# A change to a kernel

A Trainium2 kernel in raw Bass. Each change is traced through the code before it is run; then its result is given, and at the end why.

## The inputs

From the reference program:

~~~python
D_MODEL = 1024
BATCH = 1
SEQ = 1024
DEPTH = 1
D_MIX = D_MODEL
ATTN_WIDTH = D_MIX // 2
CONV_WIDTH = D_MIX - ATTN_WIDTH
DV = 128
N_ATTN_HEADS = ATTN_WIDTH // DV
DK = DV // 2
ROT_DIM = DK // 4
ROPE_THETA = 500000.0
Q_COLS = N_ATTN_HEADS * 2 * DK
K_COLS = N_ATTN_HEADS * 2 * DK
V_COLS = N_ATTN_HEADS * DV
IN_COLS = Q_COLS + K_COLS + V_COLS + 3 * CONV_WIDTH
CONV_K = 3
Q_BLOCK = 128
NORM_EPS = 1e-6
N_GROUPS = 4
EXPERTS_PER_GROUP = 8
N_EXPERTS = N_GROUPS * EXPERTS_PER_GROUP
TOP_K = 2
D_FF_EXPERT = D_MODEL // 2
MOE_BLOCK = 256
kernel_name = "hymba_diffattn_shortconv_hiermoe"
_drawn_inputs = setup_inputs
def setup_inputs(seed: int = 0) -> dict:
    key = jax.random.key(seed)
    ks = jax.random.split(key, 24)
    f32 = jnp.float32
    def nrm(k, shape, scale):
        return jax.random.normal(k, shape, f32) * scale
    def gain(k, shape):
        return 1.0 + 0.02 * jax.random.normal(k, shape, f32)
    x = jax.random.normal(ks[0], (BATCH, SEQ, D_MODEL), f32)
    offsets = jax.random.randint(ks[1], (BATCH, 1), 0, 1024, dtype=jnp.int32)
    positions = (offsets + jnp.arange(SEQ, dtype=jnp.int32)[None, :]).astype(jnp.int32)
    return {
        "x": x,
        "positions": positions,
        "attn_norm_gain": gain(ks[2], (DEPTH, D_MODEL)),
        "w_in": nrm(ks[3], (DEPTH, D_MODEL, IN_COLS), D_MODEL ** -0.5),
        "q_norm_gain": gain(ks[4], (DEPTH, DK)),
        "k_norm_gain": gain(ks[5], (DEPTH, DK)),
        "lambda_q1": nrm(ks[6], (DEPTH, DK), 0.1),
        "lambda_k1": nrm(ks[7], (DEPTH, DK), 0.1),
        "lambda_q2": nrm(ks[8], (DEPTH, DK), 0.1),
        "lambda_k2": nrm(ks[9], (DEPTH, DK), 0.1),
        "subln_gain": gain(ks[10], (DEPTH, DV)),
        "conv_w": nrm(ks[11], (DEPTH, CONV_K, CONV_WIDTH), CONV_K ** -0.5),
        "conv_out_gain": gain(ks[12], (DEPTH, CONV_WIDTH)),
        "w_out": nrm(ks[13], (DEPTH, D_MIX, D_MODEL), D_MIX ** -0.5),
        "ffn_norm_gain": gain(ks[14], (DEPTH, D_MODEL)),
        "w_group_router": nrm(ks[15], (DEPTH, D_MODEL, N_GROUPS), D_MODEL ** -0.5),
        "w_expert_router": nrm(ks[16], (DEPTH, N_GROUPS, D_MODEL, EXPERTS_PER_GROUP), D_MODEL ** -0.5),
        "w_gate": nrm(ks[17], (DEPTH, N_EXPERTS, D_MODEL, D_FF_EXPERT), D_MODEL ** -0.5),
        "w_up": nrm(ks[18], (DEPTH, N_EXPERTS, D_MODEL, D_FF_EXPERT), D_MODEL ** -0.5),
        "w_down": nrm(ks[19], (DEPTH, N_EXPERTS, D_FF_EXPERT, D_MODEL), D_FF_EXPERT ** -0.5),
    }
def setup_inputs(seed=0):
    import zlib
    import numpy as np
    out = dict(_drawn_inputs(seed))
    spreads = {}
    factors = {'q_norm_gain': 3.172,
     'k_norm_gain': 3.496,
     'lambda_q1': 2.882,
     'lambda_k2': 6.07,
     'subln_gain': 11.991,
     'conv_out_gain': 10.747,
     'ffn_norm_gain': 6.108}
    for name, (base, spread) in spreads.items():
        noise = np.random.default_rng([zlib.crc32(name.encode()), seed]).standard_normal(out[name].shape)
        drawn = base * np.exp(spread * noise) if base else spread * noise
        out[name] = __import__('jax').numpy.asarray(drawn.astype(out[name].dtype))
    for name, factor in factors.items():
        out[name] = (out[name] * factor).astype(out[name].dtype)
    return out
~~~

## The kernel

This version passes the check below. Parts that the changes do not touch are left out, as marked.

~~~python
from contextlib import ExitStack
import concourse.bass as bass
from concourse import mybir
F32 = mybir.dt.float32
F32R = mybir.dt.float32r
BF16 = mybir.dt.bfloat16
U32 = mybir.dt.uint32
I32 = mybir.dt.int32
ALU = mybir.AluOpType
ACT = mybir.ActivationFunctionType
AX = mybir.AxisListType
P = 128
T = 1024
D = 1024
# ... lines 15 to 31 left out
E = GROUPS * PER_GROUP
FF = 512
FC = FF // P
# ... lines 35 to 38 left out
SLOTS = 96
# ... lines 40 to 44 left out
RING = 15
HI = 4
# ... lines 47 to 74 left out
def layer_kernel(nc, x, positions, attn_norm_gain, w_in, q_norm_gain, k_norm_gain, lambda_q1,
# ... lines 76 to 78 left out
    with ctx:
# ... lines 80 to 85 left out
        ps = ctx.enter_context(nc.psum_tensor("banks", [P, 8, 512], F32))
# ... lines 87 to 184 left out
        hid = [at(f"hid{b}", 180 + 2 * b, [SLOTS, FC, P]) for b in range(2)]
        hidT_hi = [at(f"hidT_hi{b}", 184 + 1.5 * b, [P, FC, SLOTS], F32R) for b in range(2)]
        hidT_lo = [at(f"hidT_lo{b}", 187 + 1.5 * b, [P, FC, SLOTS], F32R) for b in range(2)]
        silu = at("silu", 190, [SLOTS, FF])
        y_sb = [at(f"y_sb{b}", 192 + 4 * b, [SLOTS, D]) for b in range(2)]
# ... lines 190 to 192 left out
        spare_hT = at("spare_hT", 171, [P, FC, SLOTS])
# ... lines 194 to 226 left out
        def load_part(eng, e, q, buffer, done):
# ... lines 228 to 231 left out
            else:
                rows_of = w_down[0, bass.ds(e, 1)].rearrange("a (p c) n -> p (a c) n", c=FC)
# ... lines 234 to 241 left out
        s.ps, s.ident, s.ident_b, s.causal_b, s.before_b, s.ones_b = ps, ident, ident_b, causal_b, before_b, ones_b
# ... lines 243 to 274 left out
        s.w_spare, s.y_sb, s.hidT_hi, s.rT_hi, s.silu = w_spare, y_sb, hidT_hi, rT_hi, silu
        s.hidT_lo, s.rT_lo, s.hid, s.spare_xT = hidT_lo, rT_lo, hid, spare_xT
# ... lines 277 to 280 left out
def front(nc, sem, s, later, spare):
    ps = s.ps
# ... lines 283 to 449 left out
    with nc.Block() as block:
# ... lines 451 to 675 left out
        def _(act):
# ... lines 677 to 681 left out
            def round_x(t):
                act.wait_ge(xn_turned, t + 1)
                act.copy(tile_of(s.xT_hi, t).rearrange("p (a c) q -> p a c q", a=2),
# ... lines 685 to 701 left out
            def take_projection(p):
# ... lines 703 to 708 left out
                act.copy(v_of(t, h), ps[:, p % 2, 256:384]).then_inc(v_copied, 1)
            def round_k(p):
                h, t = head_tile(p)
                act.wait_ge(k_turned, p + 1)
                act.copy(k_of(t, h), ps[:, 6 + p % 2, 0:256].rearrange("p (m q) -> p m q", m=2)).then_inc(k_hi_ready, 1)
            def copy_c(n):
# ... lines 715 to 718 left out
                act.copy(s.c_sb[:], ps[:, 2 + n % 2, :]).then_inc(c_copied, 1)
            def round_qt(g):
                act.wait_ge(q_turned, g + 1)
                act.copy(s.qt_hi[g % 2][:], ps[:, 5, 256:512].rearrange("p (m q) -> p m q", m=2)).then_inc(qt_hi_ready, 1)
# ... lines 723 to 728 left out
            def copy_maps(g, part):
# ... lines 730 to 734 left out
                act.copy(s.mapsT[:, 4 * part:4 * part + n, :], ps[:, 4, 0:n * P].rearrange("p (k q) -> p k q", q=P)).then_inc(
# ... lines 736 to 749 left out
            def round_mc(i):
# ... lines 751 to 754 left out
                act.copy(s.mc_hi[:], s.mixC[:, :, t * P:(t + 1) * P]).then_inc(mc_hi_ready, 1)
# ... lines 756 to 771 left out
            def copy_hnT(i, part):
# ... lines 773 to 775 left out
                act.copy(s.hnT[:, 4 * part:4 * part + 4, :], ps[:, h_bank(i, part), :].rearrange("p (c q) -> p c q", q=P)).then_inc(hnT_copied, 1)
# ... lines 777 to 793 left out
            def split_hi(i):
                act.wait_ge(s.loaded[i], s.landed(i))
                act.copy(s.w_hi[i][:], s.raw[i][:]).then_inc(s.hi_ready, 1)
# ... lines 797 to 839 left out
            for g in range(SLOTS_2):
# ... lines 841 to 863 left out
                for k in chunks_at(g):
                    act.wait_ge(wo_in[0], 16)
                    act.copy(s.wo_hi[:, wo_at(k), :], s.wo_raw[:, wo_at(k), :]).then_inc(wo_hi_ready, 1)
# ... lines 867 to 1261 left out
        def _(pe):
# ... lines 1263 to 1270 left out
            def project(p):
                h, t = head_tile(p)
                hi, lo = tile_of(s.xT_hi, t), tile_of(s.xT_lo, t)
# ... lines 1274 to 1278 left out
                for c in range(KC):
                    if t == 0:
                        pe.wait_ge(q_lo_ready, KC * h + c + 1)
                    pe.matmul(o, hi[:, c, :], s.q_hi[:, c, :], start=(c == 0), stop=False)
                    pe.matmul(o, hi[:, c, :], s.q_lo[:, c, :], start=False, stop=False)
                    ins = pe.matmul(o, lo[:, c, :], s.q_hi[:, c, :], start=False, stop=(c == KC - 1))
# ... lines 1285 to 1390 left out
            def multiply_out(i, q):
# ... lines 1392 to 1410 left out
                for k in range(4):
# ... lines 1412 to 1414 left out
                    hi = s.mc_hi[:, k, :] if q < 2 else s.ma_hi[i % 2][:, k, :]
                    lo = s.mc_lo[:, k, :] if q < 2 else s.ma_lo[i % 2][:, k, :]
                    pe.matmul(o, hi, s.wo_hi[:, kk, cols], start=(q < 2 and k == 0), stop=False)
                    pe.matmul(o, hi, s.wo_lo[:, kk, cols], start=False, stop=False)
                    ins = pe.matmul(o, lo, s.wo_hi[:, kk, cols], start=False, stop=(q >= 2 and k == 3))
# ... lines 1420 to 1574 left out
    x.entry = place(s.at, large, "entry_s", [P, TOP_K * NT, 2, SPARE])
    x.in_slot = place(s.at, large, "in_slot_s", [P, TOP_K * NT, SLOTS])
    x.passed = place(s.at, large, "passed", [P, SPARE, E])
    x.which = place(s.at, large, "which", [P, TOP_K * NT, E])
    x.beyond = place(s.at, large, "beyond", [P, TOP_K * NT, MORE])
    return x
def spare_count(dve, do, s, x):
    mul, add = ALU.mult, ALU.add
    row = lambda a, k, m: a.unsqueeze(1).to_broadcast([P, k, m])
    col = lambda a, k, m: a.unsqueeze(2).to_broadcast([P, k, m])
    do(dve.tensor_tensor(x.over[:], col(s.cnt[:], E, MORE), row(s.full[:], E, MORE), ALU.is_gt))
    do(dve.reduce_sum(x.extra[:], x.over[:], axis=AX.X))
    do(dve.memset(x.ones_e[:], 1.0))
    do(dve.tensor_tensor_scan(x.ends[:], x.ones_e[:], x.extra[:], 0.0, mul, add))
    do(dve.tensor_copy(s.spare_n[:], x.ends[:, E - 1:E]))
def spare_places(dve, do, s, x):
    mul, add, sub = ALU.mult, ALU.add, ALU.subtract
    row = lambda a, k, m: a.unsqueeze(1).to_broadcast([P, k, m])
    col = lambda a, k, m: a.unsqueeze(2).to_broadcast([P, k, m])
    do(dve.tensor_tensor(x.starts[:], x.ends[:], x.extra[:], sub))
    do(dve.tensor_tensor(x.passed[:], row(x.ends[:], SPARE, E), col(s.iota_b[:], SPARE, E), ALU.is_le))
    do(dve.reduce_sum(x.spare_f[:], x.passed[:], axis=AX.X))
    do(dve.tensor_scalar(s.spare_e[:], x.spare_f[:], E - 1.0, None, ALU.min))
def spare_choices(dve, do, s, x):
    n = TOP_K * NT
    mul, add = ALU.mult, ALU.add
    flat = lambda a: a.rearrange("p k t -> p (k t)")
    row = lambda a, k, m: a.unsqueeze(1).to_broadcast([P, k, m])
    col = lambda a, k, m: a.unsqueeze(2).to_broadcast([P, k, m])
    do(dve.tensor_tensor(x.which[:], s.hot[:].rearrange("p k t e -> p (k t) e"), row(x.starts[:], n, E), mul))
    do(dve.reduce_sum(x.first[:], x.which[:], axis=AX.X))
    do(dve.tensor_tensor(x.beyond[:], col(flat(s.slot[:]), n, MORE), row(s.full[:], n, MORE), ALU.is_ge))
    do(dve.reduce_sum(x.nth[:], x.beyond[:], axis=AX.X))
    do(dve.scalar_tensor_tensor(flat(s.slot[:]), x.nth[:], -float(SLOTS), flat(s.slot[:]), mul, add))
    do(dve.tensor_scalar(x.later[:], x.nth[:], 1.0, None, ALU.min))
    do(dve.tensor_tensor(x.first[:], x.first[:], x.nth[:], add))
    do(dve.tensor_tensor(x.first[:], x.first[:], x.later[:], mul))
    do(dve.tensor_scalar(x.first[:], x.first[:], -1.0, None, add))
def spare_parts(dve, do, s, x):
    n = TOP_K * NT
    eq, mul = ALU.is_equal, ALU.mult
    flat = lambda a: a.rearrange("p k t -> p (k t)")
    col = lambda a, k, m: a.unsqueeze(2).to_broadcast([P, k, m])
    do(dve.tensor_tensor(x.in_slot[:], col(flat(s.slot[:]), n, SLOTS), s.iota_r[:].unsqueeze(1).to_broadcast([P, n, SLOTS]), eq))
    do(dve.tensor_tensor(x.in_block[:], col(x.first[:], n, SPARE), s.iota_b[:].unsqueeze(1).to_broadcast([P, n, SPARE]), eq))
    for k in range(TOP_K):
        part = slice(k * NT, (k + 1) * NT)
        do(dve.tensor_tensor(x.entry[:, part, 0, :], x.in_block[:, part, :], col(s.tok[:], NT, SPARE), mul))
    do(dve.tensor_tensor(x.entry[:, :, 1, :], x.in_block[:], col(flat(s.weight[:]), n, SPARE), mul))
def spare_columns(dve, do, s, x):
    do(dve.tensor_copy(x.table_f[:], s.ps[0:SLOTS, 3, 0:2 * SPARE].rearrange("p (a b) -> p a b", a=2)))
    do(dve.tensor_scalar(s.table_i[:, E:], x.table_f[:, 0, :], float(NO_TOKEN), None, ALU.add))
    do(dve.tensor_copy(s.table_w[:, E:], x.table_f[:, 1, :]))
def experts(nc, sem, s):
    ps = s.ps
    rows_in = s.rows_in
    scattered = sem("scattered")
    rows_turned = [sem(f"rows_turned{n}") for n in range(2)]
    rT_hi_ready = sem("rT_hi_ready")
    rT_lo_ready = sem("rT_lo_ready")
    silu_ready = sem("silu_ready")
    hid_ready = sem("hid_ready")
    hid_turned = sem("hid_turned")
    hT_hi_ready = sem("hT_hi_ready")
    hT_lo_ready = sem("hT_lo_ready")
    y_ready = sem("y_ready")
    spare_steps = sem("spare_steps")
    spare_counted = sem("spare_counted")
    sp_tab = spare_rooms(s)
    AHEAD = 2
    SPARE_TURN, SPARE_STEPS = 6, 5
    def tile_of(t, p):
        return PLACE.get((t, p) if p < 4 else (t - 1, p))
    def half(n):
        return slice(n * KC // 2, (n + 1) * KC // 2)
    def rows_bank(e, n):
        return 5 if e == 0 and n == 1 else 4
    def turned_rows(e, n):
        return ps[:, rows_bank(e, n), :].rearrange("p (c q) -> p c q", q=P)[:, :, 0:SLOTS]
    def turned_hid():
# ... lines 1655 to 1660 stand in the diff
            s.load_tile(sp, i)
    def gpsimd(pool):
        last_row = pool.to_reg(T - 1)
        def gather(e):
            pool.wait_ge(rows_turned[1], e - 1)
            pool.indirect_dma_start(
                out=s.rows[e % 2][:].rearrange("p c q -> p (c q)"), out_offset=None, in_=s.xn2_rows,
                in_offset=bass.IndirectOffsetOnAxis(ap=s.table_i[:, e:e + 1], axis=0),
                bounds_check=last_row, oob_is_err=False).then_inc(rows_in[e % 2], 16)
        def scatter(e):
            pool.wait_ge(y_ready, e + 1 if e < E - 1 else e + 2)
            if e >= 1:
                pool.wait_ge(scattered, e * 16)
            pool.indirect_dma_start(
                out=s.out_rows, out_offset=bass.IndirectOffsetOnAxis(ap=s.table_i[:, e:e + 1], axis=0),
                in_=s.y_sb[e % 2][:], in_offset=None, bounds_check=last_row, oob_is_err=False,
                compute_op=ALU.add).then_inc(scattered, 16)
        for e in range(E):
            if e + 2 < E:
                gather(e + 2)
            if e >= 2:
                scatter(e - 2)
        for e in range(E - 2, E):
            scatter(e)
    def scalar(act):
        def split_hi(i):
            if i >= HI:
                act.wait_ge(s.loaded[i % RING], s.landed(i))
                act.wait_ge(s.used, i - HI + 1)
                act.copy(s.w_hi[i % HI][:], s.raw[i % RING][:]).then_inc(s.hi_ready, 1)
        def round_rows(e, n):
            act.wait_ge(rows_turned[n], e + 1)
            act.copy(s.rT_hi[e % 2][:, half(n), :], turned_rows(e, n)).then_inc(rT_hi_ready, 1)
        def activate(e):
            act.wait_ge(s.used, PLACE[e, 2] + 1)
            act.activation(s.silu[:], ps[0:SLOTS, gate_banks(e), :], ACT.Silu).then_inc(silu_ready, 1)
        def round_hid(e):
            act.wait_ge(hid_turned, e + 1)
            act.copy(s.hidT_hi[e % 2][:], turned_hid()).then_inc(hT_hi_ready, 1)
        def copy_y(e):
            act.wait_ge(s.used, PLACE[e, 5] + 1)
            if e >= 2:
                act.wait_ge(scattered, (e - 1) * 16)
            act.copy(s.y_sb[e % 2][:].rearrange("p (a n) -> p a n", a=2), ps[0:SLOTS, 2:4, :]).then_inc(y_ready, 1)
        round_rows(0, 0)
        round_rows(0, 1)
        for t in range(E):
            for p in range(6):
                i = tile_of(t, p)
                if i is not None:
                    split_hi(i)
                if p == 0 and 1 <= t:
                    round_rows(t, 1)
                    activate(t - 1)
                if p == 3 and t + 1 < E:
                    round_rows(t + 1, 0)
                if p == 2 and t >= 2:
                    copy_y(t - 2)
                if p == 3 and 1 <= t:
                    round_hid(t - 1)
        split_hi(tile_of(E, 4))
        activate(E - 1)
        split_hi(tile_of(E, 5))
        round_hid(E - 1)
# ... lines 1725 to 1731 stand in the diff
            if i >= AHEAD:
                dve.wait_ge(s.hi_ready, i + 1)
                dve.tensor_tensor(s.w_lo[i % RING][:], s.raw[i % RING][:], s.w_hi[i % HI][:].bitcast(F32),
                                  ALU.subtract).then_inc(s.lo_ready, 1)
        def low_rows(e, n):
            dve.wait_ge(rT_hi_ready, 2 * e + n + 1)
            dve.tensor_tensor(s.rT_lo[e % 2][:, half(n), :], turned_rows(e, n), s.rT_hi[e % 2][:, half(n), :].bitcast(F32),
                              ALU.subtract).then_inc(rT_lo_ready, 1)
        def hidden(e):
            dve.wait_ge(silu_ready, e + 1)
            dve.wait_ge(s.used, PLACE[e, 3] + 1)
            dve.scalar_tensor_tensor(s.hid[e % 2][:].rearrange("s c p -> s p c"),
                                     s.silu[:].rearrange("s (p c) -> s p c", c=FC), s.table_w[:, e:e + 1],
                                     ps[0:SLOTS, gate_banks(e) + 1, :].rearrange("s (p c) -> s p c", c=FC),
                                     ALU.mult, ALU.mult).then_inc(hid_ready, 1)
        def low_hid(e):
            dve.wait_ge(hT_hi_ready, e + 1)
            dve.tensor_tensor(s.hidT_lo[e % 2][:], turned_hid(), s.hidT_hi[e % 2][:].bitcast(F32),
                              ALU.subtract).then_inc(hT_lo_ready, 1)
        for t in range(E):
            for p in range(6):
                i = tile_of(t, p)
                if t == 0 and p == 0:
                    low_rows(0, 0)
                    low_rows(0, 1)
                if i is not None:
                    split_lo(i)
                if p == 0 and 1 <= t < E:
                    low_rows(t, 1)
                if p == 1 and 1 <= t <= E:
                    hidden(t - 1)
                if p == 3 and t + 1 < E:
                    low_rows(t + 1, 0)
                if p == 3 and 1 <= t <= E:
                    low_hid(t - 1)
# ... lines 1767 to 1779 stand in the diff
                pe.wait_ge(rows_in[e % 2], (e // 2 + 1) * 16)
            if e >= 1:
                pe.wait_ge(rT_lo_ready, 2 * e + n)
            for c in range(KC // 2):
                ins = pe.transpose(ps[:, rows_bank(e, n), c * P:c * P + SLOTS], s.rows[e % 2][:, n * KC // 2 + c, :], s.ident[0:SLOTS, 0:SLOTS])
            ins.then_inc(rows_turned[n], 1)
        def turn_hid(e):
            pe.wait_ge(hid_ready, e + 1)
            pe.wait_ge(rT_lo_ready, 2)
            if e >= 1:
                pe.wait_ge(hT_lo_ready, e)
            for c in range(FC):
                ins = pe.transpose(ps[:, 5, c * P:c * P + SLOTS], s.hid[e % 2][:, c, :], s.ident[0:SLOTS, 0:SLOTS])
            ins.then_inc(hid_turned, 1)
        def gate_up(e, q):
            i = PLACE[e, q]
            if q == 0:
                pe.wait_ge(rT_lo_ready, 2 * e + 1)
            if q == 2:
                pe.wait_ge(rT_lo_ready, 2 * e + 2)
            pe.wait_ge(s.lo_ready, i + 1)
            hi = s.w_hi[i % HI][:].rearrange("p (c n) -> p c n", c=4)
            lo = s.w_lo[i % RING][:].rearrange("p (c n) -> p c n", c=4)
            o = ps[0:SLOTS, gate_banks(e) + q % 2, :]
            for c4 in range(4):
                c = 4 * (q // 2) + c4
                pe.matmul(o, s.rT_hi[e % 2][:, c, :], hi[:, c4, :], start=(c == 0), stop=False)
                pe.matmul(o, s.rT_hi[e % 2][:, c, :], lo[:, c4, :], start=False, stop=False)
                ins = pe.matmul(o, s.rT_lo[e % 2][:, c, :], hi[:, c4, :], start=False, stop=(c == KC - 1))
            ins.then_inc(s.used, 1)
        def down(e, q):
# ... lines 1811 to 1817 stand in the diff
            lo = s.w_lo[i % RING][:].rearrange("p (c n) -> p c n", c=2)
# ... lines 1819 to 1829 stand in the diff
        for t in range(E + 1):
            if t < E:
                gate_up(t, 0)
            if t + 1 < E:
                turn_rows(t + 1, 0)
            if t < E:
                gate_up(t, 1)
            if 1 <= t < E:
                turn_hid(t - 1)
            if t < E:
                gate_up(t, 2)
                gate_up(t, 3)
            if t + 1 < E:
                turn_rows(t + 1, 1)
            if t >= 1:
                down(t - 1, 4)
                if t == E - 1:
                    turn_hid(t)
                down(t - 1, 5)
    x = sp_tab
    x.scattered, x.y_ready, x.counted = scattered, y_ready, spare_counted
    x.steps, x.steps_done = spare_steps, SPARE_STEPS
    x.sync, x.gpsimd, x.scalar, x.vector, x.tensor = sync, gpsimd, scalar, vector, tensor
    return x
def spare_blocks(nc, sem, s, x):
    ps = s.ps
    spare_idx = sem("spare_idx")
    spare_rows = sem("spare_rows")
    spare_loaded = [sem(f"spare_loaded{k}") for k in range(3)]
    spare_turned = sem("spare_turned")
    spare_xT_ready = sem("spare_xT_ready")
    spare_gated = sem("spare_gated")
    spare_silu = sem("spare_silu")
    spare_hid = sem("spare_hid")
    spare_hid_turned = sem("spare_hid_turned")
    spare_hT_ready = sem("spare_hT_ready")
    spare_down = sem("spare_down")
    spare_y = sem("spare_y")
    spare_waited = sem("spare_waited")
    spare_known = sem("spare_known")
    def each(eng, body, first=None):
        eng.wait_ge(x.counted, 1)
        n = eng.value_load(s.spare_n[0:1, 0:1], min_val=0, max_val=SPARE)
        with eng.If(n > 0):
            if first is not None:
                first()
            with eng.Fori(0, SPARE) as i:
                with eng.If(n > i):
                    body(i)
            eng.nop()
        eng.nop()
    def before_done(eng, i):
        eng.wait_ge(x.scattered, i * 16 + E * 16)
    def sync(sp):
        def body(i):
            before_done(sp, i)
            e = sp.value_load(s.spare_e[0:1, bass.ds(i, 1)], min_val=0, max_val=E - 1)
            for q in range(6):
                s.load_part(sp, e, q, s.raw[q], spare_loaded[q // 2])
        def known():
            sp.wait_ge(spare_known, 1)
        each(sp, body, known)
    def gpsimd(pool):
        last_row = pool.to_reg(T - 1)
        def body(i):
            pool.wait_ge(spare_idx, i * 2 + 1)
            pool.sem_inc(spare_waited, 1)
            pool.indirect_dma_start(
                out=s.rows[0][:].rearrange("p c q -> p (c q)"), out_offset=None, in_=s.xn2_rows,
                in_offset=bass.IndirectOffsetOnAxis(ap=s.idx_spare[:, 0:1], axis=0),
                bounds_check=last_row, oob_is_err=False).then_inc(spare_rows, 16)
            pool.wait_ge(spare_y, i + 1)
            pool.sem_inc(spare_waited, 1)
            pool.indirect_dma_start(
                out=s.out_rows, out_offset=bass.IndirectOffsetOnAxis(ap=s.idx_spare[:, 0:1], axis=0),
                in_=s.y_sb[0][:], in_offset=None, bounds_check=last_row, oob_is_err=False,
                compute_op=ALU.add).then_inc(x.scattered, 16)
            before_done(pool, i + 1)
        each(pool, body)
    def scalar(act):
# ... lines 1910 to 1913 left out
    def vector(dve):
# ... lines 1915 to 1925 left out
        def body(i):
# ... lines 1927 to 1934 left out
            dve.scalar_tensor_tensor(s.hid[0][:].rearrange("s c p -> s p c"),
                                     s.silu[:].rearrange("s (p c) -> s p c", c=FC), s.w_spare[:],
                                     ps[0:SLOTS, 1, :].rearrange("s (p c) -> s p c", c=FC),
# ... lines 1938 to 1941 left out
            dve.tensor_copy(s.y_sb[0][:].rearrange("p (a n) -> p a n", a=2), ps[0:SLOTS, 2:4, :]).then_inc(spare_y, 1)
        each(dve, body, tables)
    def tensor(pe):
        def body(i):
# ... lines 1946 to 1957 left out
            for c in range(FC):
# ... lines 1959 to 1961 left out
            for c in range(FC):
                pe.wait_ge(spare_loaded[2], i * 32 + 32)
                w = s.raw[4 + c // 2][:].rearrange("p (c n) -> p c n", c=2)
                for n in range(2):
                    ins = pe.matmul(ps[0:SLOTS, 2 + n, :], s.spare_hT[:, c, :], w[:, c % 2, n * 512:(n + 1) * 512],
                                    start=(c == 0), stop=(c == FC - 1))
# ... lines 1968 to 1997 left out
~~~

## The check

Each version is built for the chip and then run in the instruction-level simulator with its race detector on. The run must end, and the outputs must be finite and agree with the reference within bounds. A version can fail by a data race, a semaphore race, a deadlock, NaN or inf, wrong values, a read of memory that it has not written, or a refusal by the build. The simulator fills memory that was never written with NaN and refuses most reads of bytes that still belong to an earlier tile.

## Change 1, to the kernel above

~~~diff
--- before.py
+++ after.py
@@ -1655,6 +1655,8 @@
         return ps[:, 5, :].rearrange("p (c q) -> p c q", q=P)[:, :, 0:SLOTS]
     def gate_banks(e):
         return 6 * (e % 2)
+    def down_bank(e):
+        return gate_banks(E - 2) if e == E - 1 else 2
     def sync(sp):
         for i in range(RING, len(ORDER)):
             sp.wait_ge(s.used, i - RING + 1)
@@ -1725,7 +1727,7 @@
         copy_y(E - 2)
         act.wait_ge(s.used, PLACE[E - 1, 5] + 1)
         act.wait_ge(scattered, (E - 2) * 16)
-        act.copy(s.y_sb[(E - 1) % 2][:, 0:512], ps[0:SLOTS, 2, :]).then_inc(y_ready, 1)
+        act.copy(s.y_sb[(E - 1) % 2][:, 0:512], ps[0:SLOTS, down_bank(E - 1), :]).then_inc(y_ready, 1)
     def vector(dve):
         own = Order(dve, spare_steps)
         def split_lo(i):
@@ -1767,13 +1769,14 @@
                 if p == 2 and t == SPARE_TURN:
                     spare_count(dve, own.then, s, sp_tab)
                     dve.sem_inc(spare_counted, 1)
+        hidden(E - 1)
         split_lo(tile_of(E, 4))
-        hidden(E - 1)
+        low_hid(E - 1)
         split_lo(tile_of(E, 5))
-        low_hid(E - 1)
         dve.wait_ge(s.used, PLACE[E - 1, 5] + 1)
         dve.wait_ge(scattered, (E - 2) * 16)
-        dve.tensor_copy(s.y_sb[(E - 1) % 2][:, 512:1024], ps[0:SLOTS, 3, :]).then_inc(y_ready, 1)
+        dve.wait_ge(y_ready, E - 1)
+        dve.tensor_copy(s.y_sb[(E - 1) % 2][:, 512:1024], ps[0:SLOTS, down_bank(E - 1) + 1, :]).then_inc(y_ready, 1)
     def tensor(pe):
         def turn_rows(e, n):
             if n == 0:
@@ -1811,7 +1814,9 @@
             i = PLACE[e, q]
             if q == 4:
                 pe.wait_ge(hT_lo_ready, e + 1)
-                if e >= 1:
+                if e == E - 1:
+                    pe.wait_ge(hid_ready, e)
+                elif e >= 1:
                     pe.wait_ge(y_ready, e)
             pe.wait_ge(s.lo_ready, i + 1)
             hi = s.w_hi[i % HI][:].rearrange("p (c n) -> p c n", c=2)
@@ -1819,11 +1824,11 @@
             for c2 in range(2):
                 c = 2 * (q - 4) + c2
                 for n in range(2):
-                    pe.matmul(ps[0:SLOTS, 2 + n, :], s.hidT_hi[e % 2][:, c, :], hi[:, c2, n * 512:(n + 1) * 512], start=(c == 0), stop=False)
+                    pe.matmul(ps[0:SLOTS, down_bank(e) + n, :], s.hidT_hi[e % 2][:, c, :], hi[:, c2, n * 512:(n + 1) * 512], start=(c == 0), stop=False)
                 for n in range(2):
-                    pe.matmul(ps[0:SLOTS, 2 + n, :], s.hidT_hi[e % 2][:, c, :], lo[:, c2, n * 512:(n + 1) * 512], start=False, stop=False)
+                    pe.matmul(ps[0:SLOTS, down_bank(e) + n, :], s.hidT_hi[e % 2][:, c, :], lo[:, c2, n * 512:(n + 1) * 512], start=False, stop=False)
                 for n in range(2):
-                    ins = pe.matmul(ps[0:SLOTS, 2 + n, :], s.hidT_lo[e % 2][:, c, :], hi[:, c2, n * 512:(n + 1) * 512], start=False, stop=(c == FC - 1))
+                    ins = pe.matmul(ps[0:SLOTS, down_bank(e) + n, :], s.hidT_lo[e % 2][:, c, :], hi[:, c2, n * 512:(n + 1) * 512], start=False, stop=(c == FC - 1))
             ins.then_inc(s.used, 1)
         turn_rows(0, 0)
         turn_rows(0, 1)
~~~

### Trace

1. Hunks in order.
- New `down_bank(e)`: `gate_banks(E - 2)` for the last expert, otherwise 2.
- Scalar: the last half copy of `y_sb[1]` reads bank `down_bank(E - 1)` instead of 2.
- Vector tail: `hidden(E-1)` and `low_hid(E-1)` each move ahead of one `split_lo`. A wait `y_ready >= E - 1` is added. The last copy reads bank `down_bank(E - 1) + 1` instead of 3.
- Tensor `down`, q = 4: for the last expert the wait on `y_ready` is replaced by `hid_ready >= e`.
- The three matmul outputs in `down` use `down_bank(e) + n`.

2. Numbers. E = GROUPS * PER_GROUP = 32. `gate_banks(30)` = 0 and `gate_banks(31)` = 6, so `down(31)` writes banks 0 and 1, while `down(30)` still writes 2 and 3. `ORDER` itself is not printed. The tensor loop increments `used` once per tile in the order gate_up(t,0..3), down(t-1,4), down(t-1,5), and the waits `used >= PLACE + 1` fit only that order. Then t = 0 gives tiles 0..3 and t = 1 gives 4..9. At t = 31 come 184..187 for (31,0..3), 188 and 189 for (30,4) and (30,5). Last are 190 and 191 for (31,4) and (31,5).

3. Do banks 0 and 1 still have readers when `down(31, 4)` starts? Expert 30 put gate in bank 0 and up in bank 1. Bank 0 is read by `activate(30)` and bank 1 by `hidden(30)`. `hidden(30)` starts with `dve.wait_ge(silu_ready, e + 1)` = 31, so it follows `activate(30)`. Its `.then_inc(hid_ready, 1)` is the 31st increment. The new wait is `hid_ready >= 31`, exactly that one. `turn_hid(31)`, earlier on the same queue, has already waited for 32. Both readers are finished.

4. Accumulation in the new banks. For q = 4, c2 = 0 gives c = 0, so the first matmul on each of banks 0 and 1 has `start=True`. The Trainium skill's PSUM page says such a matmul clears the written bits of the bank over the quadrants it writes. The output is 96 partitions, as were the gate outputs. Expert 30's groups there ended at `gate_up(30, 3)`, and each n has its own bank, so no open group loses bits. The output is 512 fp32, one bank. Legal.

5. The dropped wait: what did `y_ready >= 31` protect? It kept `down(31)` from overwriting banks 2 and 3 before `copy_y(30)` read them. `down(31)` no longer touches those. `copy_y(30)` on the scalar engine may now run beside `down(31)` matmuls: banks 2, 3 against banks 0, 1. Different banks do not collide under the PSUM page's rule. `copy_y(30)` itself waits `used >= 190`, so `down(30, 5)` is complete.

6. That wait also ordered the count of `y_ready`. Could the vector engine's last increment come before `copy_y(30)` and let `scatter(30)`, which waits `y_ready >= 31`, send a half-written `y_sb[0]`? Without the wait, `used` can now reach 192 while `copy_y(30)` is pending. The added line is `dve.wait_ge(y_ready, E - 1)`, 31. Increments 1..31 come only from `copy_y(0..30)` on one FIFO engine. The scalar's final copy follows `copy_y(30)`, and the vector's follows its own wait. So the 31st increment is always `copy_y(30)`. `scatter(31)` waits e + 2 = 33, which needs both halves in either order, and no printed wait asks for 32. The suspicion closes at the added wait.

7. The new vector wait and deadlock: `copy_y(30)` needs `used >= 190` and `scattered >= 464`. The latter comes from `scatter(28)`, which needs `y_ready` 29. Nothing there depends on the vector's last copy.

8. Reordered vector tail. `hidden(31)` needs `silu_ready` 32 and `used` 188. On the scalar queue, `split_hi(190)` waits `used >= 187` and `activate(31)` waits `used >= 187`. The tensor queue reaches 188 with `lo_ready` 188, from the loop at t = 31, p = 3, and with `hid_ready` 31 for `turn_hid(30)`, from p = 1. No dependence on `split_lo(190)`.

`low_hid(31)` needs `round_hid(31)`, which follows `split_hi(191)` (`used >= 188`) and needs `hid_turned` 32. `turn_hid(31)` sits after `down(30, 4)`, which needs `lo_ready` 189, `hT_lo_ready` 31 and `y_ready` 30. The first two come from the vector loop; the last is `copy_y(29)` at scalar t = 31, p = 2. `split_lo(191)` afterwards only needs `hi_ready` 192, already given before `round_hid(31)`. `down(31, 4)` then has `lo_ready` 191 and `hT_lo_ready` 32, and `down(31, 5)` has `lo_ready` 192. No cycle.

9. Buffers under the new order.
- `hid[1]`: last read by `turn_hid(29)`, long before `used` 188.
- `silu`: rewritten by `activate(31)` after `used` 187, which lies after `turn_hid(30)` waited for `hidden(30)`.
- `hidT_lo[1]`: last read by `down(29, 5)`, before `turn_hid(31)` on the tensor queue.
- `w_hi[2]` and `w_hi[3]` hold tiles 190 and 191. No later split overwrites them, so a later `split_lo` is safe.
- Bank 5 is read by `low_hid(31)` with no tensor write to it in that window, since `down(30, 5)` writes 2 and 3.

10. The last copies. The scalar reads bank 0 and the vector reads bank 1, both after `used >= 192`. They may overlap, on different banks. `y_sb[1]` was last read by `scatter(29)`, and `scattered >= 480` covers it. The two engines write disjoint columns 0:512 and 512:1024.

11. Spare blocks reuse banks 0 to 3. Could the spare table, read from bank 3 by `spare_columns`, be written by the tensor engine while `copy_y(30)` still reads bank 3? The tensor lines that write it are left out. Its inputs `x.entry` and `x.in_slot` are made by `spare_parts`, whose call is left out too. Only `spare_count` is seen in the vector loop, and `tables` runs after the vector tail. If the parts are made there, as `each(dve, body, tables)` suggests, the table follows the vector's new `y_ready >= 31` wait and thus `copy_y(30)`.

For the bodies, the gpsimd gather comes after `scatter(31)` with `y_ready` 33, and the sync loads wait `scattered >= 512`. The down matmuls wait on `spare_loaded`, so they follow all these reads. The gate and up lines are left out, but need the same gathered rows and loaded weights.

12. Weighing. The riskiest new access is `down(31)` writing banks 0 and 1 while `copy_y(30)` is pending. The bank reuse is closed by `pe.wait_ge(hid_ready, e)`, and the semaphore count by `dve.wait_ge(y_ready, E - 1)`. The reordered tail has no cycle. What remains uncertain is the unprinted spare table code. The forecast is a pass.

Verdict before the run: it passes the check (chance of passing: 88 in 100).

### Result

The version passed the check. It also gave the right result on a Trainium2 chip.

## Why change 1 passed

A near version failed with a semaphore race:

~~~text
SemaphoreRace: DVE (I-6371) increments semaphore 132:y_ready from 32 to 33 and is not ordered after Pool (I-1681)'s wait for it >= 31, which can be met by Activation (I-3727) (incremented it to 31) and also by this update: on hardware the wait may pass after either.
~~~

From that version to this one:

~~~diff
--- before.py
+++ after.py
@@ -1776,4 +1776,5 @@
         dve.wait_ge(s.used, PLACE[E - 1, 5] + 1)
         dve.wait_ge(scattered, (E - 2) * 16)
+        dve.wait_ge(y_ready, E - 1)
         dve.tensor_copy(s.y_sb[(E - 1) % 2][:, 512:1024], ps[0:SLOTS, down_bank(E - 1) + 1, :]).then_inc(y_ready, 1)
     def tensor(pe):
~~~

The place most likely to break was the `y_ready` count. Change 1 drops `pe.wait_ge(y_ready, e)` for the last expert, so `down(31)` no longer waits for `copy_y(30)`. That wait had also put the vector engine's last increment after `copy_y(30)`: its copy waits `used >= 192`, which needed `down(31)`.

Without it, `scatter(30)`'s wait `y_ready >= 31` could be met by 30 scalar increments plus the vector one, while `y_sb[0]` is still being written. The near version lacks only `dve.wait_ge(y_ready, E - 1)`. Its message names that case: the DVE increment is not ordered after Pool's wait for `>= 31`, which an Activation increment or the DVE update can meet. Reading that Pool wait as `scatter(30)`'s is likely, from the value 31; the message gives no line. The rule, that in this kernel, with increments of 1 on `y_ready` and a `>=` wait, an increment which the wait does not count must be ordered after the wait or after the increments that it counts, fits the message.

With the line, 31 increments must come from `copy_y(0)` to `copy_y(30)` before the vector engine adds its own.

The bank reuse holds separately: `pe.wait_ge(hid_ready, e)` at 31 follows `hidden(30)`, which follows `activate(30)`, the readers of banks 1 and 0.

The trace in hindsight. The forecast was right, and step 6 decided it: it found the early increment and closed it at the added wait, the case the near version's message reports.

Step 9 argues loosely: "after `turn_hid(30)` waited for `hidden(30)`" covers `silu`, and that holds, since `turn_hid(30)` precedes `gate_up(31, 2)`, whose increment makes `used` 187.

The counts agree on recount: 6 tiles per trip from t = 1, so 190 and 191 for expert 31, and 33 increments of `y_ready`.

Step 2 rests on the unprinted `ORDER`, inferred from the `used` waits. Step 11 rests on left-out lines for the spare table; the pass reports nothing against it on the paths that it ran, and the correct chip result agrees.

To carry over. When a change removes a wait to free a buffer or bank, check whether that wait also ordered increments by two engines on one semaphore, so that an intermediate count still names one producer.
